# A change to a kernel

A Trainium2 kernel in Tile for eight cores. Each change is traced through the code before it is run; then its result is given, and at the end why.

## The inputs

From the reference program:

~~~python
D_MODEL = 2048
BATCH = 1
SEQ = 512
DEPTH = 1
SGU_WIDTH = D_MODEL // 2
SGU_CHUNK = 128
SGU_GROUPS = 8
SGU_GROUP_DIM = SGU_WIDTH // SGU_GROUPS
HY_WIDTH = D_MODEL // 2
HY_ORDER = 2
HY_SHORT = 3
HY_EMB = 33
HY_BANDS = (HY_EMB - 1) // 2
HY_FILTER_HIDDEN = 64
HY_DIRS = 2
HY_DECAY_TARGET = 1e-2
HY_FAST_DECAY = 0.3
HY_SLOW_DECAY = 1.5
HY_FILTER_INIT_SCALE = 0.05
N_BRANCHES = 2
D_FF = 4 * D_MODEL
IN_WIDTH = 2 * SGU_WIDTH + (HY_ORDER + 1) * HY_WIDTH + N_BRANCHES * D_MODEL
N_MOD = 6
DEEPNORM_ALPHA = (2.0 * DEPTH) ** 0.25
DEEPNORM_BETA = (8.0 * DEPTH) ** -0.25
LN_EPS = 1e-5
kernel_name = "hybrid_gmlp_hyena_deepnorm_adaln_block"
~~~

The reference program's inputs, by name, type and shape, before any split over the cores:

~~~text
x: bfloat16 [1, 512, 2048]
c: bfloat16 [1, 2048]
w_ada: bfloat16 [1, 2048, 12288]
b_ada: bfloat16 [1, 12288]
w_in: bfloat16 [1, 2048, 9216]
b_in: bfloat16 [1, 9216]
sgu_ln_g: bfloat16 [1, 1024]
sgu_ln_b: bfloat16 [1, 1024]
sgu_w: bfloat16 [1, 8, 128, 128]
sgu_b: bfloat16 [1, 8, 128]
hy_conv_w: bfloat16 [1, 3, 3072]
hy_conv_b: bfloat16 [1, 3072]
hy_w1: bfloat16 [1, 33, 64]
hy_b1: bfloat16 [1, 64]
hy_w2: bfloat16 [1, 64, 64]
hy_b2: bfloat16 [1, 64]
hy_freq: bfloat16 [1, 64]
hy_w3: bfloat16 [1, 64, 4096]
hy_skip: bfloat16 [1, 2, 1024]
w_branch_a: bfloat16 [1, 1024, 2048]
w_branch_b: bfloat16 [1, 1024, 2048]
w_o: bfloat16 [1, 2048, 2048]
b_o: bfloat16 [1, 2048]
ln1_g: bfloat16 [1, 2048]
ln1_b: bfloat16 [1, 2048]
w_m1: bfloat16 [1, 2048, 8192]
b_m1: bfloat16 [1, 8192]
w_m2: bfloat16 [1, 8192, 2048]
b_m2: bfloat16 [1, 2048]
ln2_g: bfloat16 [1, 2048]
ln2_b: bfloat16 [1, 2048]
~~~

## The kernel

This version passes the check below. Parts that the changes do not touch are left out, as marked.

~~~python
import math
from contextlib import contextmanager
import ml_dtypes
import numpy as np
import concourse.bass as bass
import concourse.tile as tile
from concourse import mybir
BF = mybir.dt.bfloat16
F32 = mybir.dt.float32
ACT = mybir.ActivationFunctionType
ALU = mybir.AluOpType
AX = mybir.AxisListType
GROUPS = [list(range(8))]
AXES = ("core_a", "core_b", "hbm")
L = 512
ALPHA = 2.0 ** 0.25
EPS = 1e-5
MAGIC = 1.5 * 2.0 ** 23
def input_shard_spec():
    return {
        "x": (None, AXES, None),
        "c": (None, AXES),
# ... lines 23 to 39 left out
def _split3(a):
    a = a.astype(np.float32)
    hi = a.astype(ml_dtypes.bfloat16)
    r = a - hi.astype(np.float32)
    mid = r.astype(ml_dtypes.bfloat16)
    lo = (r - mid.astype(np.float32)).astype(ml_dtypes.bfloat16)
    return hi, mid, lo
def _tiles(m):
    return np.ascontiguousarray(m.reshape(-1, 128, m.shape[1]).transpose(1, 0, 2))
# ... lines 49 to 75 left out
def kernel(tc, ins, outs):
    nc = tc.nc
    class Ordered:
        def __init__(self, eng, names):
            self.eng, self.names = eng, names
        def __getattr__(self, n):
            f = getattr(self.eng, n)
            if n not in self.names:
                return f
            return lambda *a, **k: tc.keep_in_program_order(f(*a, **k))
# ... lines 86 to 90 left out
    K = {n: nc.inline_tensor(a, name="const_" + n) for n, a in _constants().items()}
    I = {n: a for n, a in ins.items()}
    out = outs[0]
    dma = Ordered(nc.sync, ("dma_start",)).dma_start
    with tc.sbuf_pool(name="sb", bufs=1) as sb, tc.psum_pool(name="ps", bufs=1) as pp:
        def T(shape, dt=F32, name=None, tag=None):
            return sb.tile(list(shape), dt, name=name, tag=tag or name)
        def acc(name):
            return pp.tile([128, 512], F32, name=name, tag="acc", bufs=3)
        def ch(name):
            return pp.tile([128, 512], F32, name=name, tag="ch", bufs=3)
        turn = [0]
        def any_acc(name):
            turn[0] += 1
            return (acc, ch)[turn[0] % 2](name)
        def sm(name, shape=(128, 512), dt=F32):
            return pp.tile(list(shape), dt, name=name, tag="sm", bufs=2)
        def pinned(ins):
            seen = nc.cur_bb.bb.instructions
            at = next(i for i in range(len(seen) - 1, -1, -1) if seen[i] is ins)
            prev = next((i for i in reversed(seen[:at]) if i.engine == ins.engine), None)
            if prev is not None:
                tc.add_manual_dep(ins, prev.name, mybir.DependencyInfo(mybir.DependencyClass.NoSync, mybir.DependencyReason.DATA),
                                  reason="program order")
        @contextmanager
        def block(outs_, n, name):
            with tc.collective(replica_groups=GROUPS, shared_outs=outs_, sems=n, stream=name) as cc:
                for sig in cc.barrier_signals:
                    pinned(sig)
                yield cc
        def send(cc, i, dst, src, sync, pat, form="repeat"):
            inc = cc.remote_dma_broadcast_einops(dst, src, remote_sem=cc.sems[i], **{form: pat})
            pinned(cc.last_trigger.ins)
            cc.wait_inc(cc.sems[i], inc, acquire=[sync])
        def xchg(dst, src, pat, name):
            with block([dst], 1, name) as cc:
                send(cc, 0, dst, src, cc.shared_outs[0], pat)
# ... lines 128 to 132 left out
        def load_wada1(i):
            dma(out=wada1[:, :, i * 1024:(i + 1) * 1024], in_=wav[:, :, i * 1024:(i + 1) * 1024])
# ... lines 135 to 138 left out
        dma(out=xt[:, 0:1024], in_=I["x"][0][:, 0:1024])
# ... lines 140 to 164 left out
        KS = [2 * r + j for j in range(2) for r in range(8)]
        def load_win(k):
            dma(out=win[:, k], in_=w5[k * 128:(k + 1) * 128, 2:5, bass.ds(pid * 128, 128)])
        def load_gate(g, a, z):
            dma(out=wgt[:, g, a:z, :], in_=w4[:, g, a:z, bass.ds(pid * 256, 256)])
        def load_uv(g, a, z):
            dma(out=wuv[:, g, a:z, :], in_=wz[:, g, a:z, bass.ds(pid * 128, 128)])
        load_win(0)
        load_gate(0, 0, 2)
        w3 = T([64, 4, 128], BF, "w3", tag="a1")
        wind = T([128, 4, 128], BF, "wind", tag="a2")
        skr = T([1, 2, 128], BF, "skr")
        ct = T([128, 16384], BF, "ct")
        xz = rt[:, 8192:16384]
        xall = [xz[:, a:z].rearrange("p (r f) -> p r f", r=8) for a, z in ((0, 2048), (2048, 4096), (4096, 6144), (6144, 8192))]
        def xk(k):
            return xall[k // 4].rearrange("p r (k t) -> p k r t", t=64)[:, k % 4]
        def xf(k):
            return ct[:, k * 512:(k + 1) * 512]
        wo = ct[:, 8192:12288].rearrange("p (k c) -> p k c", c=256)
        gt = ct[:, 12288:14336].rearrange("p (n a c) -> p n a c", n=4, c=128)
        spec = ct[:, 14336:16384].rearrange("p (k i o c) -> p k i o c", k=4, i=2, o=2)
        et = T([128, 16384], BF, "et")
        kdft = et[:, 0:2048].rearrange("p (i a n f) -> p i a n f", i=2, a=2, n=2)
        fdft = et[:, 4096:6144].rearrange("p (i n f) -> p i n f", i=2, n=2)
        idft = et[:, 6144:8192].rearrange("p (i n f) -> p i n f", i=2, n=4)
        yall = [et[:, 0:4096].rearrange("p (r f) -> p r f", r=8), et[:, 8192:12288].rearrange("p (r f) -> p r f", r=8)]
        wba = et[:, 12288:14336].rearrange("p (k c) -> p k c", c=256)
        wbb = et[:, 14336:16384].rearrange("p (k c) -> p k c", c=256)
        xto = T([128, 2, 512], BF, "xto")
        pxt = [sm(f"pxt{j}", (128, 512), BF) for j in range(2)]
        def warm(n):
            p = acc("warm")
            for _ in range(n):
                pe.matmul(p[:].rearrange("p (n c) -> p n c", n=4), ones[:], ones[:].unsqueeze(1).to_broadcast([128, 4, 128]), start=True, stop=True)
        def transpose_x(j):
            for k in range(8):
                pe.transpose(pxt[j][:, k * 64:(k + 1) * 64], xt[:, (8 * j + k) * 128:(8 * j + k + 1) * 128], eye[0:64, 0:64])
# ... lines 203 to 208 left out
        pc = pp.tile([128, 2], BF, name="pc", tag="ch", bufs=3)
# ... lines 210 to 217 left out
        hl = T([64, 2, 512], BF, "hl", tag="q3")
        def sin_layer(p_in, b, nm, mid=None):
            y = T([64, 512], F32, "sy" + nm, tag=f"q{b}")
            v.tensor_scalar(y[:], p_in, fb[:, 2:3], fb[:, b:b + 1], ALU.mult, ALU.add)
            if mid:
                mid()
            n = T([64, 512], F32, "sn" + nm, tag="q2")
            v.tensor_scalar(n[:], y[:], MAGIC, MAGIC, ALU.add, ALU.subtract)
            v.tensor_tensor(y[:], y[:], n[:], ALU.subtract)
            return y
        def first_layer():
            pr0 = pp.tile([128, 4], BF, name="pr0", tag="ch", bufs=3)
            pe.transpose(pr0[0:64, 0:3], rowsf[:], eye[0:3, 0:3])
            col0 = T([64, 3], F32, "col0")
            v.tensor_copy(col0[:], pr0[0:64, 0:3])
            v.tensor_scalar(fb[:, 2:3], col0[:, 2:3], 1.0 / (2 * math.pi), None, ALU.mult)
            v.tensor_scalar(fb[:, 0:2], col0[:, 0:2], fb[:, 2:3], None, ALU.mult)
            p1 = acc("p1")
            for i in range(3):
                pe.matmul(p1[0:64, :], w1[:], feats[:, i, :], start=(i == 0), stop=(i == 2))
            return p1
        def first_sin(p1, mid):
            y1 = sin_layer(p1[0:64, :], 0, "1", mid)
            y1s.append(y1)
        y1s = []
        def second_layer():
            p2 = acc("p2")
            for i in range(2):
                pe.matmul(p2[0:64, :], w2r[:], hl[:, i, :], start=(i == 0), stop=(i == 1))
            return p2
        def modpart(lo, hi, wsl, nm, p=None, mid=None):
            n = hi - lo
            pm = p or any_acc("pm" + nm)
            for q in range(n):
                if mid and q == n // 2:
                    mid()
                for j in range(2):
                    pe.matmul(pm[:, q:q + 1], wsl(j, q), csil[:, j:j + 1], start=(j == 0), stop=(j == 1))
            part = T([128, n], F32, "mpart" + nm)
            s.copy(part[:], pm[:, 0:n])
            return part
        def modsum(al, lo, hi):
            v.tensor_reduce(mods[:, lo:hi], al.rearrange("p r f -> p f r"), AX.X, ALU.add)
            v.tensor_tensor(mods[:, lo:hi], mods[:, lo:hi], badc[:, lo:hi], ALU.add)
        pb = sm("pb", (128, 96), BF)
        badc = T([128, 96], F32, "badc")
        def bias():
            pe.transpose(pb[:], badar[:], eye[0:96, 0:96])
            v.tensor_copy(badc[:], pb[:])
            v.tensor_scalar(badc[:, 16:32], badc[:, 16:32], 1.0, None, ALU.add)
        def mpiece(h, nm, p=None, mid=None):
            return modpart(0, 16, lambda j, q: wada1[:, j, (q // 8 * 16 + 8 * h + q % 8) * 128:(q // 8 * 16 + 8 * h + q % 8 + 1) * 128], nm, p=p, mid=mid)
        mv = mods[:, 0:32].rearrange("p (s h k) -> p h s k", s=2, h=2)
        bav = badc[:, 0:32].rearrange("p (s h k) -> p h s k", s=2, h=2)
        def modsum1(h, al):
            v.tensor_reduce(mv[:, h], al[:].rearrange("p r (s k) -> p s k r", s=2), AX.X, ALU.add)
            v.tensor_tensor(mv[:, h], mv[:, h], bav[:, h], ALU.add)
        def modulate(k):
            v.tensor_scalar(xf(k).rearrange("p (r t) -> p r t", r=8), xk(k), mods[:, 16 + k:17 + k], mods[:, k:k + 1], ALU.mult, ALU.add)
        mpa = mpiece(0, "a", None, lambda: warm(1))
# ... lines 278 to 303 left out
        dma(out=fdft, in_=K["fdft"][:, :, :, :])
        load_uv(0, 0, 8)
        dma(out=idft, in_=K["idft"][:, :, :, :])
# ... lines 307 to 309 left out
        dma(out=wba, in_=I["w_branch_a"][0].rearrange("(k p) c -> p k c", p=128))
        dma(out=wbb, in_=I["w_branch_b"][0].rearrange("(k p) c -> p k c", p=128))
        wada2 = rt[:].rearrange("p (b j c) -> p b j c", b=4, j=2)
        wm1 = rt[:].rearrange("p (b k c) -> p b k c", b=4, k=16)
        l2r = T([128, 3, 256], BF, "l2r")
        def load_ada(a, z):
            for i in range(a, z):
                dma(out=wada2[:, i], in_=wav[:, :, 4096 + i * 2048:6144 + i * 2048])
        w3p = T([64, 2, 2, 128], BF, "w3p", tag="a3")
        def w3_sums():
            v.tensor_tensor(w3p[:, 0], w3[:, 0:2], w3[:, 2:4], ALU.add)
            v.tensor_tensor(w3p[:, 1], w3[:, 0:2], w3[:, 2:4], ALU.subtract)
        def filt(n):
            p = (acc if n == 2 else sm)(f"pg{n}")
            pe.matmul(p[:], h2f[:, n * 128:(n + 1) * 128], w3p[:].rearrange("h a b c -> h (a b c)"), start=True, stop=True)
            v.tensor_tensor(gt[:, n], p[:].rearrange("p (a c) -> p a c", c=128),
                            wind[:, n, :].unsqueeze(1).to_broadcast([128, 4, 128]), ALU.mult)
            if n == 0:
                v.scalar_tensor_tensor(gt[0:1, 0, 0:2, :], skr[:], 1.0 / 512.0, gt[0:1, 0, 0:2, :], ALU.mult, ALU.add)
        pacc = {g: ch(f"pin{g}") for g in (2, 3, 4)}
        pg0 = [acc(f"pgt0{j}") for j in range(2)]
        def inproj(k):
            for g in (2, 3, 4):
                pe.matmul(pacc[g][:], win[:, k, g - 2, :], xf(k), start=(k == 0), stop=(k == 15))
            for j in range(2):
                pe.matmul(pg0[j][:], wgt[:, 0, k, j * 128:(j + 1) * 128], xf(k), start=(k == 0), stop=(k == 15))
        def spectrum(kt):
            ps = [sm(f"psp{kt}{a}") for a in range(2)]
            for a in range(2):
                for ri in range(2):
                    for n in range(2):
                        pe.matmul(ps[a][:, ri * 256:(ri + 1) * 256], kdft[:, ri, a, n, kt * 128:(kt + 1) * 128],
                                  gt[:, 2 * a + n, 2 * ri:2 * ri + 2, :].rearrange("p a c -> p (a c)"), start=(n == 0), stop=(n == 1))
            se = T([128, 512], F32, f"se{kt}", tag="q3")
            s.copy(se[:], ps[0][:])
            for a, op in ((0, ALU.add), (1, ALU.subtract)):
                v.tensor_tensor(spec[:, kt + 2 * a].rearrange("p a b c -> p (a b c)"), se[:], ps[1][:], op)
# ... lines 347 to 371 left out
        mal = [T([128, 8, 16], F32, f"mal1{h}") for h in range(2)]
        xown = T([128, 8, 2, 64], BF, "xown", tag="st1")
        with block([mal[0][:], mal[1][:]] + xall, 6, "in") as cc:
# ... lines 375 to 377 left out
            def first_tiles():
                modsum1(0, mal[0])
                modulate(0)
                modulate(1)
# ... lines 382 to 391 left out
            transpose_x(1)
            s.copy(xto[:, 1, 0:256], pxt[1][:, 0:256])
            inproj(2)
            inproj(3)
            p2 = second_layer()
            mpb1 = mpiece(1, "b1", sm("pmb1"))
            y2 = sin_layer(p2[0:64, :], 1, "2")
            h2f = T([64, 512], BF, "h2f", tag="a4")
            s.activation(h2f[:], y2[:], ACT.Sin, scale=6.283185)
            send(cc, 2, mal[1][:], mpb1[:], mal[1][:], "R p f -> S p R f")
            send(cc, 3, xall[2], xto[:, 1, 0:256], xall[2], "R p f -> S p R f")
            s.copy(xto[:, 1, 256:512], pxt[1][:, 256:512])
            send(cc, 5, xall[3], xto[:, 1, 256:512], xall[3], "R p f -> S p R f")
            for k in range(4, 8):
                inproj(k)
            modsum1(1, mal[1])
            for k in range(8, 16):
                modulate(k)
        load_ada(0, 1)
        wsT = T([128, 128], BF, "wsT")
        rsr = T([1, 128], F32, "rsr", tag="vsq")
        lbr = T([1, 128], F32, "lbr")
        cola = T([128, 21], F32, "cola")
        rb = T([128, 128], F32, "rb")
        def sgu_rows(i):
            if i == 0:
                pwt = sm("pwt", (128, 128), BF)
                pe.transpose(pwt[:], sgw[:], eye[:])
                s.copy(wsT[:], pwt[:])
            elif i == 1:
                prs = sm("prs")
                pe.matmul(prs[0:1, 0:128], ones[:, 0:1], wsT[:], start=True, stop=True)
                s.copy(rsr[:], prs[0:1, 0:128])
                s.copy(lbr[:], lbrb[:])
            elif i == 2:
                prb = sm("prb")
                pe.matmul(prb[:, 0:128], lbr[:], rsr[:], start=True, stop=False)
                pe.matmul(prb[:, 0:128], ones[0:1, :], sbrb[:], start=False, stop=True)
                s.copy(rb[:], prb[:, 0:128])
            else:
                pra = sm("pra", (128, 21), BF)
                pe.transpose(pra[:], rowsa[:], eye[0:21, 0:21])
                s.copy(cola[:], pra[:])
        for i in range(8, 16):
            inproj(i)
            if i == 9:
                w3_sums()
                filt(0)
                sgu_rows(0)
            if i == 10:
                filt(1)
                sgu_rows(1)
            if i == 11:
# ... lines 445 to 459 left out
        def conv_a(g):
            s.activation(zps[g][:, 1:513], pacc[2 + g][:], ACT.Identity, bias=cola[:, 2 + g:3 + g])
            s.activation(c0s[g][:], zps[g][:, 0:512], ACT.Identity, bias=cola[:, 18 + g:19 + g], scale=cola[:, 9 + g:10 + g])
        def conv_v(g):
            zp, c0 = zps[g], c0s[g]
            v.scalar_tensor_tensor(c0[:], zp[:, 1:513], cola[:, 12 + g:13 + g], c0[:], ALU.mult, ALU.add)
            v.scalar_tensor_tensor(zc[:, g, :], zp[:, 2:514], cola[:, 15 + g:16 + g], c0[:], ALU.mult, ALU.add)
        ut = T([128, 4, 128], BF, "ut0", tag="b0")
        x1t = T([128, 4, 128], BF, "x1t", tag="b1")
        def fold(src):
            eo = T([128, 2, 256], BF, f"eo{src}", tag=("b2", "b3")[src])
            v.tensor_tensor(eo[:, 0, :], zc[:, src, 0:256], zc[:, src, 511:255:-1], ALU.add)
            v.tensor_tensor(eo[:, 1, :], zc[:, src, 0:256], zc[:, src, 511:255:-1], ALU.subtract)
            return eo
        def tok_major(src, dst, eo):
            p = sm(f"pzt{src}", (128, 512), BF)
            for n in range(4):
                pe.transpose(p[:, n * 128:(n + 1) * 128], eo[:, n // 2, n % 2 * 128:n % 2 * 128 + 128], eye[:])
            v.tensor_copy(dst[:].rearrange("p n c -> p (n c)"), p[:])
        gates = [[T([128, 512], BF, f"gate{g}{j}") for j in range(2)] for g in range(2)]
        pv = []
        def open_gate(g, j, p):
            s.activation(gates[g][j][:], p[:], ACT.Sigmoid, bias=cola[:, 5 + 2 * g + j:6 + 2 * g + j])
        def gate_steps():
            pv.append(acc("pv"))
            pe.matmul(pv[0][:].rearrange("p (n c) -> p n c", n=4), ones[0:1, :], vbr[:].unsqueeze(1).to_broadcast([1, 4, 128]),
                      start=True, stop=False, skip_group_check=True)
            for k in range(16):
                for n in range(4):
                    pe.matmul(pv[0][:, n * 128:(n + 1) * 128], xf(k)[:, n * 128:(n + 1) * 128], wuv[:, 1, k, :],
                              start=False, stop=(k == 15 and n == 3), skip_group_check=True)
                yield
            p = acc("pu")
            for k in range(16):
                pe.matmul(p[:], wuv[:, 0, k, :], xf(k), start=(k == 0), stop=(k == 15))
                if k == 15:
                    s.activation(uT[:], p[:], ACT.Gelu, bias=cola[:, 0:1])
                yield
            for j in range(2):
                p = acc(f"pgt1{j}")
                for k in range(16):
                    pe.matmul(p[:], wgt[:, 1, k, j * 128:(j + 1) * 128], xf(k), start=(k == 0), stop=(k == 15))
                    if k == 15:
                        open_gate(1, j, p)
                    yield
        steps = gate_steps()
        def fill(n):
            for _ in range(n):
                next(steps, None)
        conv_a(0)
        conv_v(0)
        eo = fold(0)
        open_gate(0, 0, pg0[0])
        conv_a(1)
        conv_a(2)
        open_gate(0, 1, pg0[1])
        uT = T([128, 512], BF, "uT", tag="a0")
        fill(13)
        tok_major(0, ut, eo)
        conv_v(1)
        eo = fold(1)
        fill(3)
        vg = T([128, 4, 128], F32, "vg", tag="q5")
        vst = T([128, 8], F32, "vst")
        vsq = T([128, 128], F32, "vsq")
        for n in range(4):
            s.activation(vg[:, n, :], pv[0][:, n * 128:(n + 1) * 128], ACT.Gelu, accum_out=vst[:, n:n + 1])
        for n in range(4):
            s.activation(vsq[:], vg[:, n, :], ACT.Square, accum_out=vst[:, 4 + n:5 + n])
        s.copy(wada2[0:1, 1:4, 0, 0:1], vst[0:1, 0:3].unsqueeze(2))
        load_ada(1, 4)
        dma(out=wo, in_=I["w_o"][0].rearrange("(k p) c -> p k c", p=128))
        vsa = T([128, 8, 8], F32, "vsa")
        with block([vsa[:], xown[:], yall[0], yall[1]], 4, "y") as cc:
            send(cc, 0, vsa[:], vst[:], vsa[:], "R p f -> S p R f")
            send(cc, 3, xown[:].rearrange("p r j t -> p r (j t)"),
                 xto[:].rearrange("p h (s q) -> p (h s) q", s=4), xown[:].rearrange("p r j t -> p r (j t)"),
                 "R p S f -> S p R f", "rearrange")
            yfs = [T([128, 4, 128], BF, f"yf{i}", tag=("b3", "a1")[i]) for i in range(2)]
            def forward(o, u):
                pf = [ch(f"pf{o}{i}") for i in range(2)]
                for i in range(2):
                    for kt in range(4):
                        for n in range(2):
                            pe.matmul(pf[i][:, kt * 128:(kt + 1) * 128], fdft[:, i, n, kt * 128:(kt + 1) * 128], u[:, 2 * i + n, :],
                                      start=(n == 0), stop=(n == 1))
                return pf
            def product(o, pf):
                uc = pf[0][:].rearrange("p (k c) -> p k c", c=128)
                us = pf[1][:].rearrange("p (k c) -> p k c", c=128)
                kr = spec[:, :, 0, o, :]
                ki = spec[:, :, 1, o, :]
                tmp = [T([128, 4, 128], BF, f"ct{i}", tag=f"q{i}") for i in range(4)]
                v.tensor_tensor(tmp[0][:], uc, kr, ALU.mult)
                v.tensor_tensor(tmp[3][:], uc, ki, ALU.mult)
                v.tensor_tensor(tmp[1][:], us, ki, ALU.mult)
                v.tensor_tensor(yfs[0][:], tmp[0][:], tmp[1][:], ALU.subtract)
                v.tensor_tensor(tmp[2][:], us, kr, ALU.mult)
                v.tensor_tensor(yfs[1][:], tmp[2][:], tmp[3][:], ALU.add)
            t2 = [T([128, 512], F32, f"cvt{i}", tag=f"z{i}") for i in range(2)]
            for i in range(2):
                pool.tensor_scalar(t2[i][:], zps[2][:, 1 + i:513 + i], cola[:, 14 + 3 * i:15 + 3 * i], None, ALU.mult)
                pool.tensor_tensor(zc[:, 2, :] if i else c0s[2][:], c0s[2][:], t2[i][:], ALU.add)
            pf = forward(0, ut)
            fill(3)
            tok_major(1, x1t, eo)
            product(0, pf)
            fill(13)
            pi = ch("pi0")
            for i in range(2):
                for n in range(2):
                    for kt in range(4):
                        c = (2 * i + n) * 128
                        pe.matmul(pi[:, c:c + 128], idft[:, i, kt, n * 128:(n + 1) * 128], yfs[i][:, kt, :], start=(kt == 0), stop=(kt == 3))
            ut1 = T([128, 4, 128], BF, "ut1", tag="b2")
            um = [T([128, 2, 256], BF, f"um{i}", tag=f"q{i}") for i in range(2)]
# ... lines 576 to 579 left out
            for i in range(2):
                v.tensor_tensor(ut1[:, 2 * i:2 * i + 2, :].rearrange("p n c -> p (n c)"), um[i][:, 0, :], um[i][:, 1, :], ALU.add)
            prw = sm("prw", (128, 16), BF)
            pe.transpose(prw[:, 0:15], rowsb[:], eye[0:15, 0:15])
            colb = T([128, 15], F32, "colb")
# ... lines 585 to 610 left out
            send(cc, 1, yall[0], ya[:], yall[0], "R p f -> S p R f")
            fill(5)
            pi = ch("pi1")
            for i in range(2):
                for kt in range(4):
                    pe.matmul(pi[:, i * 256:(i + 1) * 256], yfs[i][:, kt, :], idft[:, i, kt, :], start=(kt == 0), stop=(kt == 3))
            yb = T([128, 512], BF, "yb", tag="b4")
            di = T([128, 256], F32, "di", tag="q2")
            s.copy(di[:], pi[:, 256:512])
            sd = T([128, 2, 256], F32, "sd", tag="q3")
            v.tensor_tensor(sd[:, 0, :], pi[:, 0:256], di[:], ALU.add)
            v.tensor_tensor(sd[:, 1, :], pi[:, 0:256], di[:], ALU.subtract)
            v.tensor_tensor(yb[:, 0:256], sd[:, 0, :], zc[:, 2, 0:256], ALU.mult)
            v.tensor_tensor(yb[:, 511:255:-1], sd[:, 1, :], zc[:, 2, 511:255:-1], ALU.mult)
            send(cc, 2, yall[1], yb[:], yall[1], "R p f -> S p R f")
        fill(64)
        mpb = modpart(32, 80, lambda j, q: wada2[:, q // 16, j, q % 16 * 128:(q % 16 + 1) * 128], "b")
        malb = T([128, 8, 48], F32, "malb", tag="mal")
        mixall = ct[:, 0:8192].rearrange("p (h r j f) -> p h r j f", h=2, r=8, j=2)
        qall = T([128, 2, 8, 2, 258], BF, "qall", tag="RD")
        stall = T([8, 2, 2, 512], BF, "stall", tag="SZ")
        malg = T([128, 8, 16], F32, "malg")
        ta = T([128, 2, 512], F32, "ta", tag="RJ")
        m1v = I["w_m1"][0].rearrange("(k p) c -> p k c", p=128)
        m2v = I["w_m2"][0].rearrange("(r f p) c -> p f r c", r=8, f=8)
        wm2 = et[:].rearrange("p (f r c) -> p f r c", f=8, r=8)
        def load_wm1(c):
            for q in range(2):
                dma(out=wm1[:, c, 8 * q:8 * q + 8, :], in_=m1v[:, 8 * q:8 * q + 8, c * 256:(c + 1) * 256])
        s.copy(wm1[0:1, 0, 0:16:8, 0:1], mpb[0:1, 0:2].unsqueeze(2))
        load_wm1(0)
        def bra(h):
            hs = slice(h * 256, (h + 1) * 256)
            for j in range(2):
                p = acc(f"pa{h}{j}")
                for k in range(8):
                    pe.matmul(p[:, 0:256], wba[:, k, j * 128:(j + 1) * 128], yall[0][:, k, hs], start=(k == 0), stop=(k == 7))
                v.tensor_tensor(ta[:, j, hs], p[:, 0:256], gates[0][j][:, hs], ALU.mult)
        lng = T([128, 32], F32, "lng")
        own = T([128, 4, 2], F32, "own")
        gall = T([128, 16], F32, "gall")
        ball = T([128, 16], F32, "ball")
        gown = T([128, 2], F32, "gown")
        gbo = T([128, 2], F32, "gbo")
        with block([mixall, qall[:], stall[:], malg[:], malb[:]], 12, "mid") as cc:
            send(cc, 11, malb[:], mpb[:], malb[:], "R p f -> S p R f")
            plr = sm("plr", (128, 32), BF)
            pe.transpose(plr[:], lrow[:], eye[0:32, 0:32])
            v.tensor_copy(lng[:], plr[:])
            bra(0)
            for h in range(2):
                hs = slice(h * 256, (h + 1) * 256)
                for j in range(2):
                    mix = T([128, 256], BF, f"mix{h}{j}", tag=f"b{2 * h + j}")
                    p = ch(f"pbh{h}{j}")
                    for k in range(8):
                        pe.matmul(p[:, 0:256], wbb[:, k, j * 128:(j + 1) * 128], yall[1][:, k, hs], start=(k == 0), stop=(k == 7))
                    tb = T([128, 256], F32, f"tb{j}", tag=("a2", "a4")[j])
                    v.tensor_tensor(tb[:], p[:, 0:256], gates[1][j][:, hs], ALU.mult)
                    v.tensor_tensor(mix[:], tb[:], ta[:, j, hs], ALU.add)
                    send(cc, 2 * h + j, mixall[:, h, :, j, :], mix[:], mixall[:, h, :, j, :], "R p f -> S p R f")
                if h:
                    v.tensor_copy(wm1[0:1, 1, 0:16:8, 0:1], mix[0:1, 0:2].unsqueeze(2))
                    load_wm1(1)
                if h == 0:
                    bra(1)
            modsum(malb[:], 32, 80)
            for i in range(3):
                v.tensor_copy(own[:, i, :], mods[:, bass.ds(pidv * 2 + (32 + 16 * i), 2)])
            v.tensor_tensor(gbo[:], own[:, 0, :], colb[:, 1:3], ALU.mult)
            xb = [T([128, 512], F32, f"xb{j}", tag=f"q{2 + j}") for j in range(2)]
            for j in range(2):
                v.tensor_scalar(xb[j][:].rearrange("p (r t) -> p r t", t=64), xown[:, :, j, :], ALPHA, gbo[:, j:j + 1], ALU.mult, ALU.add)
            v.scalar_tensor_tensor(gown[:], own[:, 2, :], 1.0, colb[:, 3:5], ALU.add, ALU.mult)
            v.scalar_tensor_tensor(gall[:], mods[:, 64:80], 1.0, lng[:, 0:16], ALU.add, ALU.mult)
            v.scalar_tensor_tensor(ball[:], mods[:, 64:80], 1.0, lng[:, 16:32], ALU.add, ALU.mult)
            v.tensor_tensor(ball[:], ball[:], mods[:, 48:64], ALU.add)
            qf = qall[:, 0].rearrange("p r j f -> p (r j) f")
            v.tensor_copy(qf[:, :, 256], gall[:])
            v.tensor_copy(qf[:, :, 257], ball[:])
            r1 = T([128, 2, 512], F32, "r1", tag="RJ")
            rbf = T([128, 2, 512], BF, "rbf", tag="q4")
            rsq = T([128, 2, 512], BF, "rsq", tag="q5")
            def project(h, j):
                hs = slice(h * 256, (h + 1) * 256)
                q = T([128, 256], BF, f"qs{h}{j}", tag=("b4", "a3", "b2", "b3")[2 * h + j])
                p = any_acc(f"po{h}{j}")
                for i, k in enumerate(KS):
                    pe.matmul(p[:, 0:256], wo[:, k, j * 128:(j + 1) * 128], mixall[:, h, k // 2, k % 2, :], start=(i == 0), stop=(i == 15))
                v.scalar_tensor_tensor(r1[:, j, hs], p[:, 0:256], own[:, 0, j:j + 1], xb[j][:, hs], ALU.mult, ALU.add)
                s.activation(q[:], r1[:, j, hs], ACT.Copy, scale=gown[:, j:j + 1])
                v.tensor_copy(rbf[:, j, hs], r1[:, j, hs])
                s.activation(rsq[:, j, hs], r1[:, j, hs], ACT.Square)
                send(cc, 4 + 2 * h + j, qall[:, h, :, j, 0:256], q[:], qall[:, h, :, j, :], "R p f -> S p R f")
                if h == 1:
                    c = 2 + j
                    if j == 0:
                        v.tensor_copy(wm1[0:1, c, 0:16:8, 0:1], q[0:1, 0:2].unsqueeze(2))
                    if j == 0:
                        load_wm1(c)
            def sums(h):
                hs = slice(h * 256, (h + 1) * 256)
                pst = sm(f"pst{h}")
                for i, t in ((0, rbf), (1, rsq)):
                    for j in range(2):
                        pe.matmul(pst[0:1, i * 256:(i + 1) * 256], ones[:, 0:1], t[:, j, hs], start=(j == 0), stop=(j == 1))
                st = T([1, 2, 512], BF, f"st{h}", tag=("z1", "st1")[h])
                v.tensor_copy(st[:, 0, :], pst[0:1, :])
                v.tensor_tensor(st[:, 1, :], pst[0:1, :], st[:, 0, :], ALU.subtract)
                send(cc, 8 + h, stall[:, h], st[:], stall[:, h], "R p a f -> S (R p) a f")
            project(0, 0)
            project(0, 1)
            project(1, 0)
            sums(0)
            project(1, 1)
            mpg = modpart(80, 96, lambda j, q: wada2[:, 3, j, q * 128:(q + 1) * 128], "g")
            load_wm1(3)
            for j, n in enumerate(("ln2_g", "ln2_b", "b_m2")):
                dma(out=l2r[:, j, :], in_=I[n][:, :].to_broadcast([128, 256]))
            abr = T([128, 256], BF, "abr", tag="z1")
            dma(out=abr[:], in_=I["ln1_b"][:, bass.ds(pid * 256, 256)].to_broadcast([128, 256]))
            send(cc, 10, malg[:], mpg[:], malg[:], "R p f -> S p R f")
            def up(h, f):
                n = 258 if h == 0 else 256
                p = any_acc(f"pm1{h}{f}")
                for i, k in enumerate(KS):
                    pe.matmul(p[:, 0:n], wm1[:, f // 2, k, f % 2 * 128:f % 2 * 128 + 128], qall[:, h, k // 2, k % 2, 0:n],
                              start=(i == 0), stop=(i == 15))
                return p
# ... lines 740 to 742 left out
        std = T([128, 512], F32, "std", tag="z2")
        var = T([128, 512], F32, "var", tag="q0")
        gb = T([128, 8, 2], F32, "gb")
        rst2 = T([128, 4], F32, "rst2")
        rst = T([128, 4], F32, "rst")
        fall0 = T([128, 8, 8, 256], BF, "fall0", tag="RB")
        fall = [fall0[:], ct[:].rearrange("p (f r c) -> p f r c", f=8, r=8)]
        ftb = T([128, 4, 256], BF, "ftb", tag="q1")
        def stats(h):
            hs = slice(h * 256, (h + 1) * 256)
            ps = sm(f"pstb{h}")
            for i in range(2):
                pe.matmul(ps[:], ones[0:8, :], stall[:, h, i, :], start=(i == 0), stop=(i == 1))
            v.tensor_scalar(mub[:, hs], ps[:, 0:256], 1.0 / 2048.0, None, ALU.mult)
            v.tensor_tensor(var[:, hs], mub[:, hs], mub[:, hs], ALU.mult)
            v.scalar_tensor_tensor(var[:, hs], ps[:, 256:512], 1.0 / 2048.0, var[:, hs], ALU.mult, ALU.subtract)
            v.tensor_scalar(var[:, hs], var[:, hs], EPS, None, ALU.add)
            s.activation(std[:, hs], var[:, hs], ACT.Sqrt)
        def tok_scale(h):
            hs = slice(h * 256, (h + 1) * 256)
            pr2 = sm(f"pr2{h}")
            for n in range(2):
                for q in range(2):
# ... lines 766 to 782 left out
        def g2_diag():
            v.tensor_scalar(lg[:], colb[:, 3:5], ALPHA, None, ALU.mult)
            for j in range(2):
                v.tensor_scalar(dg[:, j, :], eye[:], own[:, 3, j:j + 1], None, ALU.mult)
            v.tensor_copy(dgh[:, 0], dg[:])
            v.tensor_tensor(dgh[:, 1], dg[:], dgh[:, 0], ALU.subtract)
        def g2_rows():
            pg2 = sm("pg2")
            for i in range(2):
                pe.matmul(pg2[:, 0:256], ones[:], dgh[:, i].rearrange("p j c -> p (j c)"), start=(i == 0), stop=(i == 1))
            v.tensor_copy(g2b[:], pg2[:, 0:256])
            v.tensor_tensor(gbm2[:], g2b[:], l2r[:, 2, :], ALU.mult)
            v.scalar_tensor_tensor(gbm2[:], abr[:], ALPHA, gbm2[:], ALU.mult, ALU.add)
        def residual(h, j):
            hs = slice(h * 256, (h + 1) * 256)
            v.tensor_tensor(r1[:, j, hs], r1[:, j, hs], mub[:, hs], ALU.subtract)
            v.tensor_scalar(x1[:, j, hs], r1[:, j, hs], lg[:, j:j + 1], None, ALU.mult)
        sall = [T([128, 8, 4 if n == 3 else 2], F32, f"sall{n}") for n in range(4)]
        with block(fall + [sall[0][:]], 17, "ffn") as cc:
            for h in range(2):
                hs = slice(h * 256, (h + 1) * 256)
                for f in range(8):
                    p = pm[h, f] if (h, f) in pm else up(h, f)
                    if f == 0:
                        pm[h, 1] = up(h, 1)
# ... lines 808 to 812 left out
                    a = T([128, 256], F32, f"fa{f % 2}", tag=("a2", "a4")[f % 2])
                    v.scalar_tensor_tensor(a[:], mub[:, hs], gb[:, f, 0:1], p[:, 0:256], ALU.mult, ALU.add)
                    v.scalar_tensor_tensor(a[:], std[:, hs], gb[:, f, 1:2], a[:], ALU.mult, ALU.add)
                    ft = T([128, 256], BF, f"ft{f}", tag=("b4", "a3", "b0", "b1")[f])[:] if f < 4 else ftb[:, f - 4, :]
                    if h == 0:
                        v.tensor_copy(wm2[0:1, f, 0, 0:1], a[0:1, 0:1])
                        dma(out=wm2[:, f], in_=m2v[:, f])
                    s.activation(a[:], a[:], ACT.Relu)
                    s.activation(ft, a[:], ACT.Square)
                    send(cc, 8 * h + f, fall[h][:, f], ft, fall[h][:, f], "R p f -> S p R f")
                    if f == 3 and h == 0:
                        modsum(malg[:], 80, 96)
                        v.tensor_copy(own[:, 3, :], mods[:, bass.ds(pidv * 2 + 80, 2)])
                    if f == 4 and h == 0:
                        g2_diag()
                    if f == 7:
                        tok_scale(h)
                    if f == 2 and h == 1:
                        g2_rows()
                    if f in (5, 6):
                        residual(h, f - 5)
            base = T([128, 4, 256], F32, "base", tag="RJ")
            oall = T([128, 4, 8, 256], BF, "oall", tag="RD")
            def down(n):
                p = any_acc(f"pm2{n}")
                fo = fall[n // 2][:, :, :, (n % 2) * 128:(n % 2) * 128 + 128]
                r2 = T([128, 256], F32, f"r2_{n % 2}", tag=("gate10", "a0")[n % 2])
                parts = 2 if n == 3 else 1
                w = 256 // parts
                s2 = T([128, 2, parts], F32, f"s2_{n}")
                r2s = T([128, 256], F32, f"r2s{n % 2}", tag=("gate11", "a1")[n % 2])
                for q in range(parts):
                    cs = slice(q * w, (q + 1) * w)
                    if q:
                        p = any_acc(f"pm2{n}h")
                    for f in range(8):
                        for r in range(8):
                            pe.matmul(p[:, cs], fo[:, f, r, :], wm2[:, f, r, cs], start=(f == 0 and r == 0), stop=(f == 7 and r == 7))
                        if n == 0 and f < 4:
                            px = sm(f"px1{f}", (128, 256), BF)
                            for j in range(2):
                                pe.transpose(px[:, j * 128:(j + 1) * 128], x1[:, j, f * 128:(f + 1) * 128], eye[:])
                            v.scalar_tensor_tensor(base[:, f, :], px[:], rst[:, f:f + 1], gbm2[:], ALU.mult, ALU.add)
                    v.scalar_tensor_tensor(r2[:, cs], p[:, cs], rst2[:, n:n + 1], g2b[:, cs], ALU.mult, ALU.mult)
                    v.tensor_tensor(r2[:, cs], r2[:, cs], base[:, n, cs], ALU.add)
                    v.tensor_reduce(s2[:, 0, q:q + 1], r2[:, cs], AX.X, ALU.add)
                    s.activation(r2s[:, cs], r2[:, cs], ACT.Square, scale=2048.0 ** -0.5, accum_out=s2[:, 1, q:q + 1])
                return r2, s2[:].rearrange("p a b -> p (a b)")
            def norm(n, r2):
                m2 = T([128, 2], F32, f"m2_{n % 2}")
                mu = T([128, 1], F32, f"mu_{n % 2}")
                rs = T([128, 1], F32, f"rs_{n % 2}")
                rs2 = T([128, 1], F32, f"rt_{n % 2}")
                parts = 2 if n == 3 else 1
                v.tensor_reduce(m2[:], sall[n][:].rearrange("p r (a b) -> p a r b", a=2), AX.XY, ALU.add)
                v.scalar_tensor_tensor(rs[:, 0:1], m2[:, 0:1], 1.0 / 2048.0 ** 2, m2[:, 0:1], ALU.mult, ALU.mult)
                v.tensor_scalar(mu[:], m2[:, 0:1], 1.0 / 2048.0, None, ALU.mult)
                v.scalar_tensor_tensor(rs[:, 0:1], m2[:, 1:2], EPS, rs[:, 0:1], ALU.add, ALU.subtract)
                s.activation(rs[:], rs[:], ACT.Sqrt)
                v.scalar_tensor_tensor(r2[:], r2[:], mu[:], l2r[:, 0, :], ALU.subtract, ALU.mult)
                v.reciprocal(rs2[:], rs[:])
                yo = T([128, 256], BF, f"yo{n % 2}", tag=f"b{2 + n % 2}")
                v.scalar_tensor_tensor(yo[:], r2[:], rs2[:], l2r[:, 1, :], ALU.mult, ALU.add)
                return yo
            r2, s2 = down(0)
            send(cc, 16, sall[0][:], s2, sall[0][:], "R p f -> S p R f")
            yo = norm(0, r2)
        with block([oall[:]] + [sall[n][:] for n in range(1, 4)], 11, "out") as cc:
            for n in range(4):
                if n:
                    r2, s2 = down(n)
                    send(cc, n, sall[n][:], s2, sall[n][:], "R p f -> S p R f")
                    yo = norm(n, r2)
                for h in range(1 if n < 3 else 4):
                    ps = slice(0, 128) if n < 3 else slice(32 * h, 32 * h + 32)
                    send(cc, 4 + n + h, oall[ps, n], yo[ps, :], oall[ps, n], "R p f -> S p R f")
                for h in range(1 if n < 3 else 4):
                    ps = slice(0, 128) if n < 3 else slice(32 * h, 32 * h + 32)
                    dma(out=out[0][n * 128 + ps.start:n * 128 + ps.stop, :], in_=oall[ps, n].rearrange("p r c -> p (r c)"))
~~~

## The check

Each version is built for the chip and then run in the instruction-level simulator with its race detector on. The run must end, and the outputs must be finite and agree with the reference within bounds. A version can fail by a data race, a semaphore race, a deadlock, NaN or inf, wrong values, a read of memory that it has not written, or a refusal by the build. The simulator fills memory that was never written with NaN and refuses most reads of bytes that still belong to an earlier tile. Tile gives a tile its slot at its first write; tiles of one tag take their slots in the order in which the code first writes them, while other ready work may be reordered; a deadlock over slots is found when the kernel is built. The race detector takes semaphore waits and drains, with what follows from them, as order. Queue order serves between TensorE's matmuls and transposes, except in the row-tile case below; on another engine it does not order a compute instruction's write after an earlier compute instruction's read, whatever the distance. It also counts as data races, when nothing orders them, two engines on one PSUM bank and 32-partition quadrant, reads included; two matmuls from different row tiles of one tiling mode into one bank and quadrant; and two Pool instructions in which different Q7 cores both read or both write the same 16 partitions, the cores being counted from each operand's start partition. A wait on an engine's compute instruction covers its earlier compute instructions. Most reads of SBUF or PSUM bytes last written under another tensor's name are refused, padding included.

## Change 1, to the kernel above

~~~diff
--- before.py
+++ after.py
@@ -181,7 +181,7 @@
             return xall[k // 4].rearrange("p r (k t) -> p k r t", t=64)[:, k % 4]
         def xf(k):
             return ct[:, k * 512:(k + 1) * 512]
-        wo = ct[:, 8192:12288].rearrange("p (k c) -> p k c", c=256)
+        wo = ct[:, 8320:12416].rearrange("p (k c) -> p k c", c=256)
         gt = ct[:, 12288:14336].rearrange("p (n a c) -> p n a c", n=4, c=128)
         spec = ct[:, 14336:16384].rearrange("p (k i o c) -> p k i o c", k=4, i=2, o=2)
         et = T([128, 16384], BF, "et")
@@ -405,7 +405,10 @@
             for k in range(4, 8):
                 inproj(k)
             modsum1(1, mal[1])
-            for k in range(8, 16):
+            for k in range(8, 12):
+                modulate(k)
+            w3_sums()
+            for k in range(12, 16):
                 modulate(k)
         load_ada(0, 1)
         wsT = T([128, 128], BF, "wsT")
@@ -435,7 +438,6 @@
         for i in range(8, 16):
             inproj(i)
             if i == 9:
-                w3_sums()
                 filt(0)
                 sgu_rows(0)
             if i == 10:
@@ -489,11 +491,13 @@
                     pe.matmul(pv[0][:, n * 128:(n + 1) * 128], xf(k)[:, n * 128:(n + 1) * 128], wuv[:, 1, k, :],
                               start=False, stop=(k == 15 and n == 3), skip_group_check=True)
                 yield
-            p = acc("pu")
+            p = sm("pu")
             for k in range(16):
                 pe.matmul(p[:], wuv[:, 0, k, :], xf(k), start=(k == 0), stop=(k == 15))
                 if k == 15:
                     s.activation(uT[:], p[:], ACT.Gelu, bias=cola[:, 0:1])
+                    open_gate(0, 0, pg0[0])
+                    open_gate(0, 1, pg0[1])
                 yield
             for j in range(2):
                 p = acc(f"pgt1{j}")
@@ -509,10 +513,8 @@
         conv_a(0)
         conv_v(0)
         eo = fold(0)
-        open_gate(0, 0, pg0[0])
         conv_a(1)
         conv_a(2)
-        open_gate(0, 1, pg0[1])
         uT = T([128, 512], BF, "uT", tag="a0")
         fill(13)
         tok_major(0, ut, eo)
@@ -526,11 +528,10 @@
             s.activation(vg[:, n, :], pv[0][:, n * 128:(n + 1) * 128], ACT.Gelu, accum_out=vst[:, n:n + 1])
         for n in range(4):
             s.activation(vsq[:], vg[:, n, :], ACT.Square, accum_out=vst[:, 4 + n:5 + n])
-        s.copy(wada2[0:1, 1:4, 0, 0:1], vst[0:1, 0:3].unsqueeze(2))
-        load_ada(1, 4)
-        dma(out=wo, in_=I["w_o"][0].rearrange("(k p) c -> p k c", p=128))
         vsa = T([128, 8, 8], F32, "vsa")
-        with block([vsa[:], xown[:], yall[0], yall[1]], 4, "y") as cc:
+        mixall = T([128, 2, 8, 2, 256], BF, "mixall", tag="RD")
+        malb = T([128, 8, 48], F32, "malb", tag="mal")
+        with block([vsa[:], xown[:], yall[0], yall[1], mixall[:], malb[:]], 9, "y") as cc:
             send(cc, 0, vsa[:], vst[:], vsa[:], "R p f -> S p R f")
             send(cc, 3, xown[:].rearrange("p r j t -> p r (j t)"),
                  xto[:].rearrange("p h (s q) -> p (h s) q", s=4), xown[:].rearrange("p r j t -> p r (j t)"),
@@ -564,6 +565,8 @@
             fill(3)
             tok_major(1, x1t, eo)
             product(0, pf)
+            v.tensor_copy(wada2[0:1, 1:4, 0, 0:1], yfs[1][0:1, 0, 0:3].unsqueeze(2))
+            load_ada(1, 4)
             fill(13)
             pi = ch("pi0")
             for i in range(2):
@@ -623,37 +626,36 @@
             v.tensor_tensor(yb[:, 0:256], sd[:, 0, :], zc[:, 2, 0:256], ALU.mult)
             v.tensor_tensor(yb[:, 511:255:-1], sd[:, 1, :], zc[:, 2, 511:255:-1], ALU.mult)
             send(cc, 2, yall[1], yb[:], yall[1], "R p f -> S p R f")
-        fill(64)
-        mpb = modpart(32, 80, lambda j, q: wada2[:, q // 16, j, q % 16 * 128:(q % 16 + 1) * 128], "b")
-        malb = T([128, 8, 48], F32, "malb", tag="mal")
-        mixall = ct[:, 0:8192].rearrange("p (h r j f) -> p h r j f", h=2, r=8, j=2)
-        qall = T([128, 2, 8, 2, 258], BF, "qall", tag="RD")
-        stall = T([8, 2, 2, 512], BF, "stall", tag="SZ")
-        malg = T([128, 8, 16], F32, "malg")
-        ta = T([128, 2, 512], F32, "ta", tag="RJ")
-        m1v = I["w_m1"][0].rearrange("(k p) c -> p k c", p=128)
-        m2v = I["w_m2"][0].rearrange("(r f p) c -> p f r c", r=8, f=8)
-        wm2 = et[:].rearrange("p (f r c) -> p f r c", f=8, r=8)
-        def load_wm1(c):
-            for q in range(2):
-                dma(out=wm1[:, c, 8 * q:8 * q + 8, :], in_=m1v[:, 8 * q:8 * q + 8, c * 256:(c + 1) * 256])
-        s.copy(wm1[0:1, 0, 0:16:8, 0:1], mpb[0:1, 0:2].unsqueeze(2))
-        load_wm1(0)
-        def bra(h):
-            hs = slice(h * 256, (h + 1) * 256)
-            for j in range(2):
-                p = acc(f"pa{h}{j}")
-                for k in range(8):
-                    pe.matmul(p[:, 0:256], wba[:, k, j * 128:(j + 1) * 128], yall[0][:, k, hs], start=(k == 0), stop=(k == 7))
-                v.tensor_tensor(ta[:, j, hs], p[:, 0:256], gates[0][j][:, hs], ALU.mult)
-        lng = T([128, 32], F32, "lng")
-        own = T([128, 4, 2], F32, "own")
-        gall = T([128, 16], F32, "gall")
-        ball = T([128, 16], F32, "ball")
-        gown = T([128, 2], F32, "gown")
-        gbo = T([128, 2], F32, "gbo")
-        with block([mixall, qall[:], stall[:], malg[:], malb[:]], 12, "mid") as cc:
-            send(cc, 11, malb[:], mpb[:], malb[:], "R p f -> S p R f")
+            v.tensor_copy(wo[0:1, 0, 0:1], yb[0:1, 0:1])
+            dma(out=wo, in_=I["w_o"][0].rearrange("(k p) c -> p k c", p=128))
+            fill(64)
+            mpb = modpart(32, 80, lambda j, q: wada2[:, q // 16, j, q % 16 * 128:(q % 16 + 1) * 128], "b")
+            qall = ct[:, 0:8256].rearrange("p (h r j f) -> p h r j f", h=2, r=8, j=2)
+            stall = T([8, 2, 2, 512], BF, "stall", tag="SZ")
+            malg = T([128, 8, 16], F32, "malg")
+            ta = T([128, 2, 512], F32, "ta", tag="RJ")
+            m1v = I["w_m1"][0].rearrange("(k p) c -> p k c", p=128)
+            m2v = I["w_m2"][0].rearrange("(r f p) c -> p f r c", r=8, f=8)
+            wm2 = et[:].rearrange("p (f r c) -> p f r c", f=8, r=8)
+            def load_wm1(c):
+                for q in range(2):
+                    dma(out=wm1[:, c, 8 * q:8 * q + 8, :], in_=m1v[:, 8 * q:8 * q + 8, c * 256:(c + 1) * 256])
+            s.copy(wm1[0:1, 0, 0:16:8, 0:1], mpb[0:1, 0:2].unsqueeze(2))
+            load_wm1(0)
+            def bra(h):
+                hs = slice(h * 256, (h + 1) * 256)
+                for j in range(2):
+                    p = acc(f"pa{h}{j}")
+                    for k in range(8):
+                        pe.matmul(p[:, 0:256], wba[:, k, j * 128:(j + 1) * 128], yall[0][:, k, hs], start=(k == 0), stop=(k == 7))
+                    v.tensor_tensor(ta[:, j, hs], p[:, 0:256], gates[0][j][:, hs], ALU.mult)
+            lng = T([128, 32], F32, "lng")
+            own = T([128, 4, 2], F32, "own")
+            gall = T([128, 16], F32, "gall")
+            ball = T([128, 16], F32, "ball")
+            gown = T([128, 2], F32, "gown")
+            gbo = T([128, 2], F32, "gbo")
+            send(cc, 8, malb[:], mpb[:], malb[:], "R p f -> S p R f")
             plr = sm("plr", (128, 32), BF)
             pe.transpose(plr[:], lrow[:], eye[0:32, 0:32])
             v.tensor_copy(lng[:], plr[:])
@@ -668,12 +670,13 @@
                     tb = T([128, 256], F32, f"tb{j}", tag=("a2", "a4")[j])
                     v.tensor_tensor(tb[:], p[:, 0:256], gates[1][j][:, hs], ALU.mult)
                     v.tensor_tensor(mix[:], tb[:], ta[:, j, hs], ALU.add)
-                    send(cc, 2 * h + j, mixall[:, h, :, j, :], mix[:], mixall[:, h, :, j, :], "R p f -> S p R f")
+                    send(cc, 4 + 2 * h + j, mixall[:, h, :, j, :], mix[:], mixall[:, h, :, j, :], "R p f -> S p R f")
                 if h:
                     v.tensor_copy(wm1[0:1, 1, 0:16:8, 0:1], mix[0:1, 0:2].unsqueeze(2))
                     load_wm1(1)
                 if h == 0:
                     bra(1)
+        with block([qall[:], stall[:], malg[:]], 7, "mid") as cc:
             modsum(malb[:], 32, 80)
             for i in range(3):
                 v.tensor_copy(own[:, i, :], mods[:, bass.ds(pidv * 2 + (32 + 16 * i), 2)])
@@ -701,7 +704,7 @@
                 s.activation(q[:], r1[:, j, hs], ACT.Copy, scale=gown[:, j:j + 1])
                 v.tensor_copy(rbf[:, j, hs], r1[:, j, hs])
                 s.activation(rsq[:, j, hs], r1[:, j, hs], ACT.Square)
-                send(cc, 4 + 2 * h + j, qall[:, h, :, j, 0:256], q[:], qall[:, h, :, j, :], "R p f -> S p R f")
+                send(cc, 2 * h + j, qall[:, h, :, j, 0:256], q[:], qall[:, h, :, j, :], "R p f -> S p R f")
                 if h == 1:
                     c = 2 + j
                     if j == 0:
@@ -717,7 +720,7 @@
                 st = T([1, 2, 512], BF, f"st{h}", tag=("z1", "st1")[h])
                 v.tensor_copy(st[:, 0, :], pst[0:1, :])
                 v.tensor_tensor(st[:, 1, :], pst[0:1, :], st[:, 0, :], ALU.subtract)
-                send(cc, 8 + h, stall[:, h], st[:], stall[:, h], "R p a f -> S (R p) a f")
+                send(cc, 4 + h, stall[:, h], st[:], stall[:, h], "R p a f -> S (R p) a f")
             project(0, 0)
             project(0, 1)
             project(1, 0)
@@ -729,7 +732,7 @@
                 dma(out=l2r[:, j, :], in_=I[n][:, :].to_broadcast([128, 256]))
             abr = T([128, 256], BF, "abr", tag="z1")
             dma(out=abr[:], in_=I["ln1_b"][:, bass.ds(pid * 256, 256)].to_broadcast([128, 256]))
-            send(cc, 10, malg[:], mpg[:], malg[:], "R p f -> S p R f")
+            send(cc, 6, malg[:], mpg[:], malg[:], "R p f -> S p R f")
             def up(h, f):
                 n = 258 if h == 0 else 256
                 p = any_acc(f"pm1{h}{f}")
~~~

### Trace

1. Hunks, in order.
 - `wo` moves from `ct` columns 8192:12288 to 8320:12416. `gt` stays at 12288:14336 and `spec` at 14336:16384.
 - `w3_sums()` moves from the `i == 9` slot to between `modulate(11)` and `modulate(12)`. It reads `w3` and writes `w3p` (tag `a3`).
 - `pu` moves from tag `acc` (3 banks) to `sm` (2 banks). Both `open_gate(0, j, pg0[j])` calls move to `k == 15` of the `pu` loop.
 - The guarded loads `load_ada(1, 4)` and `wo` leave the place before block "y". `mixall` becomes its own tile (tag `RD`), and `malb` is created before "y". Block "y" takes 9 semaphores.
 - After `product(0, pf)`: a guard write from `yfs[1]`, then `load_ada(1, 4)`.
 - The end of "y" gains the `wo` guard and load, `fill(64)`, `mpb`, the branch products and the `mixall` and `malb` sends. `qall` moves from its own tile to `ct[:, 0:8256]`.
 - Block "mid" opens later with 7 semaphores, and its sends are renumbered.

2. `wo` spans 16*256 = 4096 columns, 8320 to 12415. Does the 128-column overlap with `gt` lose filter data? The shared columns 12288:12416 are `gt[:, 0, 0, :]`. Their last readers are the `spectrum` matmuls through `gt[:, 2 * a + n, ...]`. The products read `spec`, which starts at 14336. The new `wo` load is written after the `yb` send, and both views belong to the one tile `ct`, so the late read-to-write dependency is visible locally. No overlap with live data is found here.

3. `w3_sums` uses `w3[:, 0:2]` and `w3[:, 2:4]`, both on partitions 0:64 and in SBUF, as before. Its consumer `filt(0)` comes at `i == 9`, later in the code. Lines before it are left out, but nothing printed puts an `a3` tenant between the old and new places.

4. PSUM slots: `pg0[0]`, `pg0[1]` and `pv` hold the three `acc` banks. Could `pu` starve? `fill(13)` runs pv k = 0..12, `tok_major(0)` uses an `sm` slot, and `fill(3)` runs pv k = 13..15. Inside "y", `fill(3)` gives pu k = 0..2 in one `sm` slot. `tok_major(1)` takes the other, and `fill(13)` runs pu k = 3..15. At k = 15 the Gelu and both gates run and free `pg0`, so `pgt10` finds `acc` banks. `gates[0]` is first read in `bra`, after `fill(64)`. This closes.

5. The `load_ada` guard: source `yfs[1][0:1, 0, 0:3].unsqueeze(2)` is [1, 3, 1], and so is destination `wada2[0:1, 1:4, 0, 0:1]`. `product` writes all of `yfs[1]` first. The VectorE copy is SBUF to SBUF in bf16, both on partition 0. The `wo` guard copies [1, 1] from `yb`, which is fully written. Both are legal.

6. Semaphores. "y" uses 0, 3, 1, 2, 8, then 4 + 2h + j = 4..7, which is nine indices, each once. "mid" uses 2h + j = 0..3, 4 + h = 4, 5, and 6, which is seven. The counts agree with the blocks' `n`.

7. `mixall` in tag `RD`: 2*8*2*256*2 = 16384 bytes, against 16512 for the old `qall`, so the slot does not grow on its account. The first tenant of `RD` is in left-out lines, so its last reader is not judged. The later tenant `oall` is first written in "out", after `project` has read `mixall`.

8. `qall` in `ct`: 2*8*2*258 = 8256 columns. Half h starts at 4128*h, so half 0 is 0:4128 and half 1 is 4128:8256. `wo` begins at 8320, so those two do not meet. The old contents, `xf(k)` at 0:8192, are last read by `gate_steps`, ended by `fill(64)` before "mid" opens with `qall` among its shared outputs. Columns 256 and 257 of half 1 are not written, but `up` takes `n = 256` for h = 1. Up to the end of "mid" this holds.

9. Who else owns `ct` columns 0:8256 after that? `fall = [fall0[:], ct[:].rearrange("p (f r c) -> p f r c", f=8, r=8)]` is unchanged. `fall[1][:, f]` is `ct` columns 2048*f to 2048*f + 2047. Before the change `ct` held `mixall` and `wo`, dead by then, while `qall` had its own tile. Is `qall` dead when `fall[1]` is filled?

10. In block "ffn", `p = pm[h, f] if (h, f) in pm else up(h, f)` calls `up`, whose matmuls read `qall[:, h, k // 2, k % 2, 0:n]`. The same iteration ends with `send(cc, 8 * h + f, fall[h][:, f], ft, fall[h][:, f], ...)`.
 - h = 0: sends go to `fall0`, so there is no conflict by themselves.
 - h = 1, f = 0: each core broadcasts into `ct` 0:2048 on every core, which is half 0 of `qall`.
 - h = 1, f = 1: columns 2048:4096, still half 0.
 - h = 1, f = 2: columns 4096:6144, of which 4128:6144 are half 1, the operand of every `up(1, f)`.
 - h = 1, f = 3: columns 6144:8192, more of half 1.
 - h = 1, f = 7: `up(1, 7)` still wants all of 4128:8256.

11. What could order a peer's write after this core's reads? The block's ready signals come from `cc.barrier_signals` at entry to "ffn" and are pinned there by `pinned(sig)`. The reads in question are issued after that entry. A peer's send at (1, 2) waits on the peer's own `ft`, not on this core's `up(1, 2)`. waits on arrivals, `cc.wait_inc(..., acquire=[sync])`, order readers after the write, not a peer's write after this core's earlier readers. So a peer's DMA into `ct` 4128:6144 and this core's TensorE reads of the same bytes in `up(1, 2)` have nothing between them. Likewise (1, 0) writes 0:2048 against a slow core's `up(0, 7)` reads of half 0.

12. Could the left-out lines 740-742 and 808-812 compute every `up(1, f)` ahead? Sixteen accumulators would have to be live, while PSUM has 8 banks (the Trainium skill's PSUM page) and `any_acc` alternates over six. The printed `if f == 0: pm[h, 1] = up(h, 1)` shows look-ahead inside the h loop only. Any look-ahead that fits also leaves `up(1, 7)` inside the block.

13. Would the arrival waits instead turn this into plain wrong values? `up(1, 3)` follows the acquire of `ct` 4096:6144 and would read activations in place of `qall`, so values go wrong as well. The unordered overlap already exists for `up(1, 2)`, earlier, and the detector reports it during the run, before outputs are compared.

14. Weighing: the slot, semaphore, guard and `wo` changes close. The move of `qall` into `ct` meets the unchanged `fall[1]` in the same columns while `up(1, f)` still reads them. Remote writes from peers are unordered with these reads on every schedule, and wrong sums would follow if it went unreported. The expected first failure is a data race on `ct` in block "ffn".

Verdict before the run: it fails with a data race (chance of passing: 4 in 100).

### Result

The version failed with a data race.

~~~text
concourse.bass_interp.WorkerRaceCondition: Worker process crashed during simulation: 1 (exit code 1), 2 (exit code 1), 3 (exit code -15), 5 (exit code 1), 6 (exit code 1), 7 (exit code 1), 8 (exit code 1)
Worker 1 raised bass_rust.RaceCondition: Multi-core race on ct_133: prior op issued by core 0, current op issued by core 4 (detected on core 0)
WRITE(ct_133) without proper synchronization with prior op READ(ct_133) which is core 0 PE instruction #1543, but this WRITE is only synchronized with core 0 PE instructions through #1341.
Prior Instruction I-1522 :  PE Matmult out=[dt.float32@pm107_1519_set:[[512, 128], [1, 258]]] in=[dt.bfloat16@ct_133_set+1032:[[16384, 128], [1, 258]], dt.bfloat16@rt_100_set+13440:[[16384, 128], [1, 128]]] start_tensor_calc=False stop_tensor_calc=False tile_size=(128, 128) tile_position=(0, 0) ldweights=False  layer=timed_kernel
Current Instruction I-1629 :  PL RemoteDMABroadcastHostgenTriggerAnt wait:S[Activation_88]>=68 out=[dt.bfloat16@ct_133_set:[[16384, 128], [1, 2048]]] in=[dt.bfloat16@ft0_1626_set:[[256, 128], [1, 256]]] contiguous_bytes=512 remote_sem=113 remote_sem_name=collective_12_88 local_sem_update=SyncUpdate(sync_type='semaphore', id=139, ant_name='DMAHOSTGEN2_88', update_mode='sem-add-imm', update_value=16, update_reg=None) src_stride_d=0 src_stride_i=262144 src_stride_j=0 dst_stride_s=512 dst_stride_i=262144 dst_stride_j=0 dim_i=128 dim_j=1 dst_shared=False cce=0 cce_dtype=0 replica_group_size=8 port_ [cut]
Prior Instruction Traceback:
File "kernel.py", line 808, in kernel
p = pm[h, f] if (h, f) in pm else up(h, f)
File "kernel.py", line 740, in up
pe.matmul(p[:, 0:n], wm1[:, f // 2, k, f % 2 * 128:f % 2 * 128 + 128], qall[:, h, k // 2, k % 2, 0:n],
File "kernel.py", line 85, in <lambda>
return lambda *a, **k: tc.keep_in_program_order(f(*a, **k))
~~~

## Trying a fix

Steps 10 and 11 found it: core 4's `ft0` send writes `ct` 0:2048, `fall[1][:, 0]`, while core 0's `pm107`, `up(0, 7)` at `ct` +1032 (k = 4), still reads `qall`. The last line cut. Repair: disjoint homes; `RD` is free after `project`.

~~~diff
--- before.py
+++ after.py
@@ -175,5 +175,5 @@
         wind = T([128, 4, 128], BF, "wind", tag="a2")
         skr = T([1, 2, 128], BF, "skr")
-        ct = T([128, 16384], BF, "ct")
+        ct = T([128, 16448], BF, "ct")
         xz = rt[:, 8192:16384]
         xall = [xz[:, a:z].rearrange("p (r f) -> p r f", r=8) for a, z in ((0, 2048), (2048, 4096), (4096, 6144), (6144, 8192))]
@@ -750,5 +750,7 @@
         rst = T([128, 4], F32, "rst")
         fall0 = T([128, 8, 8, 256], BF, "fall0", tag="RB")
-        fall = [fall0[:], ct[:].rearrange("p (f r c) -> p f r c", f=8, r=8)]
+        fall1 = T([128, 4, 8, 256], BF, "fall1", tag="RD")
+        fallc = ct[:, 8256:16448].rearrange("p (f r c) -> p f r c", f=4, r=8)
+        fall = [[fall0[:, f] for f in range(8)], [fall1[:, f] for f in range(4)] + [fallc[:, f] for f in range(4)]]
         ftb = T([128, 4, 256], BF, "ftb", tag="q1")
         def stats(h):
@@ -802,5 +804,5 @@
             v.tensor_scalar(x1[:, j, hs], r1[:, j, hs], lg[:, j:j + 1], None, ALU.mult)
         sall = [T([128, 8, 4 if n == 3 else 2], F32, f"sall{n}") for n in range(4)]
-        with block(fall + [sall[0][:]], 17, "ffn") as cc:
+        with block([fall0[:], fall1[:], fallc, sall[0][:]], 17, "ffn") as cc:
             for h in range(2):
                 hs = slice(h * 256, (h + 1) * 256)
@@ -823,5 +825,5 @@
                     s.activation(a[:], a[:], ACT.Relu)
                     s.activation(ft, a[:], ACT.Square)
-                    send(cc, 8 * h + f, fall[h][:, f], ft, fall[h][:, f], "R p f -> S p R f")
+                    send(cc, 8 * h + f, fall[h][f], ft, fall[h][f], "R p f -> S p R f")
                     if f == 3 and h == 0:
                         modsum(malg[:], 80, 96)
@@ -836,8 +838,8 @@
                         residual(h, f - 5)
             base = T([128, 4, 256], F32, "base", tag="RJ")
-            oall = T([128, 4, 8, 256], BF, "oall", tag="RD")
+            oall = ct[:, 0:8192].rearrange("p (n r c) -> p n r c", n=4, r=8)
             def down(n):
                 p = any_acc(f"pm2{n}")
-                fo = fall[n // 2][:, :, :, (n % 2) * 128:(n % 2) * 128 + 128]
+                fo = [t[:, :, (n % 2) * 128:(n % 2) * 128 + 128] for t in fall[n // 2]]
                 r2 = T([128, 256], F32, f"r2_{n % 2}", tag=("gate10", "a0")[n % 2])
                 parts = 2 if n == 3 else 1
@@ -851,5 +853,5 @@
                     for f in range(8):
                         for r in range(8):
-                            pe.matmul(p[:, cs], fo[:, f, r, :], wm2[:, f, r, cs], start=(f == 0 and r == 0), stop=(f == 7 and r == 7))
+                            pe.matmul(p[:, cs], fo[f][:, r, :], wm2[:, f, r, cs], start=(f == 0 and r == 0), stop=(f == 7 and r == 7))
                         if n == 0 and f < 4:
                             px = sm(f"px1{f}", (128, 256), BF)
~~~

Peers now fill `RD` and `ct` 8256:16448, whose readers `project` ended before "ffn"; `qall` keeps 0:8256 until `oall` takes 0:8192 behind the ready signals of "out", while `down` reads `fall` elsewhere. `ct` grows by 128 bytes per partition, which the smaller `RD` tenants likely offset. Risks are that space total, an unprinted use of `ct`, `RD` or `fall`, and a later fault in "out" not yet reached. Chance of passing: 80 in 100.

The patched version passed the check.

The run confirms the new homes: `fall1` in `RD`, `fallc` beside `qall`, `oall` over dead `qall`. The patch cures the fault, keeps all the change set out to do and costs 128 bytes per partition in `ct`. The offset by smaller `RD` tenants and the absence of unprinted uses rested on left-out lines; the pass shows only that the whole fits and agrees. The patched version was not run on a chip. No other printed place needs mending.

## Why change 1 failed

A ready signal of a block covers only the reads ordered before it, and `wait_inc` makes this core's later accesses of the buffers in `acquire` wait for arrivals; it does not hold a peer's write behind this core's earlier reads. So a buffer that peers fill in "ffn" may not share columns with one that this core still reads there, unless something else orders the peers' writes after those reads.

Before the change `qall` was a tile of its own, and `ct` held `mixall` and `wo`, last read before "ffn".

The printed code shows harm on a chip too (not run): unless a left-out line computes it ahead, `up(1, 3)` follows the arrival of (1, 2) in 4096:6144 and multiplies activations in place of half 1 of `qall`.

The trace in hindsight. The forecast was right. Step 9 decided it by asking whether `qall` is dead when `fall[1]` fills. Step 11's closing clause is exactly the reported pair, though steps 11 and 13 led with `up(1, 2)`.

Step 12 is false in "Sixteen accumulators would have to be live": `up(1, f)` has eight values of f; sixteen counts both halves. Eight still exceed the six slots, but slots freed during the loop are not weighed, and the step rests partly on left-out lines. The traceback settles that `up(0, 7)` was computed in its own iteration; for `up(1, 7)` that remains likely.

Step 10 says too much in "all of 4128:8256": with `n = 256`, `up(1, 7)` skips columns 256 and 257 of each block of 258. The overlap remains.

Step 13's second fault, wrong values from `up(1, 3)`, is absent from the patched version, where (1, 2) lands in `fall1`.

To carry over. When a buffer moves into a shared backing tile, list every other view of those columns. For a view that peers write later, check that its block's entry signals come after the last local access of the moved buffer, or that something else orders each peer's write after that access.
